# A change to a kernel

A Trainium2 kernel in Tile for eight cores. Each change is traced through the code before it is run; then its result is given, and at the end why.

## The inputs

From the reference program:

~~~python
D_MODEL = 1024
BATCH = 1
SEQ = 1024
DEPTH = 1
HEAD_DIM = 64
BRANCH_WIDTH = D_MODEL // 2
A_GROUPS = ((128, 1), (512, 4), (2048, 16))
A_HEADS = BRANCH_WIDTH // HEAD_DIM
B_HEADS = BRANCH_WIDTH // HEAD_DIM
B_KV_HEADS = B_HEADS // 4
M_HEADS = 4
M_HEAD_DIM = BRANCH_WIDTH // M_HEADS
N_MEM = 256
GRID_W = 64
ROPE_THETA = 10000.0
Q_BLOCK = 128
NORM_EPS = 1e-6
NEG_INF = -1e30
N_BRANCHES = 3
A_QKV = 3 * len(A_GROUPS) * A_HEADS * HEAD_DIM
B_Q = B_HEADS * HEAD_DIM
B_KV = B_KV_HEADS * HEAD_DIM
M_Q = M_HEADS * M_HEAD_DIM
SPLIT_SIZES = (A_QKV, B_Q, B_KV, B_KV, M_Q, BRANCH_WIDTH, BRANCH_WIDTH, BRANCH_WIDTH, N_BRANCHES * D_MODEL)
IN_WIDTH = A_QKV + B_Q + 2 * B_KV + M_Q + 3 * BRANCH_WIDTH + N_BRANCHES * D_MODEL
kernel_name = 'hybrid_dilated_axial_memory_block'
_drawn_inputs = setup_float32
def setup_float32(seed: int = 0) -> dict:
    key = jax.random.key(0)
    ks = jax.random.split(key, 16)
    nrm = jax.random.normal
    f32 = jnp.float32
    return {
        'x': nrm(ks[0], (BATCH, SEQ, D_MODEL), f32),
        'mem': nrm(ks[1], (BATCH, N_MEM, D_MODEL), f32),
        'g_pre': 1.0 + 0.05 * nrm(ks[2], (DEPTH, D_MODEL), f32),
        'w_in': nrm(ks[3], (DEPTH, D_MODEL, IN_WIDTH), f32) * D_MODEL ** -0.5,
        'b_merge': 0.1 * nrm(ks[4], (DEPTH, N_BRANCHES * D_MODEL), f32),
        'q_norm': 1.0 + 0.05 * nrm(ks[5], (DEPTH, HEAD_DIM), f32),
        'k_norm': 1.0 + 0.05 * nrm(ks[6], (DEPTH, HEAD_DIM), f32),
        'g_mem': 1.0 + 0.05 * nrm(ks[7], (DEPTH, D_MODEL), f32),
        'w_mem_kv': nrm(ks[8], (DEPTH, D_MODEL, 2 * M_Q), f32) * D_MODEL ** -0.5,
        'w_br_a': nrm(ks[9], (DEPTH, BRANCH_WIDTH, D_MODEL), f32) * BRANCH_WIDTH ** -0.5,
        'w_br_b': nrm(ks[10], (DEPTH, BRANCH_WIDTH, D_MODEL), f32) * BRANCH_WIDTH ** -0.5,
        'w_br_m': nrm(ks[11], (DEPTH, BRANCH_WIDTH, D_MODEL), f32) * BRANCH_WIDTH ** -0.5,
        'w_out': nrm(ks[12], (DEPTH, D_MODEL, D_MODEL), f32) * D_MODEL ** -0.5,
        'g_post': 1.0 + 0.05 * nrm(ks[13], (DEPTH, D_MODEL), f32),
    }
def setup_float32(seed=0):
    import zlib
    import numpy as np
    out = dict(_drawn_inputs(seed))
    spreads = {}
    factors = {'q_norm': 10.486, 'k_norm': 3.782, 'g_mem': 8.0, 'w_br_a': 5.11}
    for name, (base, spread) in spreads.items():
        noise = np.random.default_rng([zlib.crc32(name.encode()), seed]).standard_normal(out[name].shape)
        drawn = base * np.exp(spread * noise) if base else spread * noise
        out[name] = __import__('jax').numpy.asarray(drawn.astype(out[name].dtype))
    for name, factor in factors.items():
        out[name] = (out[name] * factor).astype(out[name].dtype)
    return out
def setup_inputs():
    return {k: jnp.asarray(v).astype(jnp.bfloat16) for k, v in setup_float32(0).items()}
~~~

## The kernel

This version passes the check below. Parts that the changes do not touch are left out, as marked.

~~~python
import numpy as np
import ml_dtypes
import concourse.bass as bass
from concourse import mybir
from concourse.libnrt import PhysicalAddress
from concourse.replica_groups import get_dma_mask_from_physical, logical_to_physical_core_id
BF = mybir.dt.bfloat16
F32 = mybir.dt.float32
ACTF = mybir.ActivationFunctionType
ALU = mybir.AluOpType
AX = mybir.AxisListType
NEG = -1e30
EPS = 1e-6
RG = [list(range(8))]
def input_shard_spec():
    return {}
def _tables():
    s = np.arange(1024).astype(np.float64)
    invA = 10000.0 ** (-np.arange(32) * 2.0 / 64)
    angA = s[None, :] * invA[:, None]
    cA = np.concatenate([np.cos(angA)] * 4, 0)
    sA = np.concatenate([-np.sin(angA), np.sin(angA)] * 2, 0)
# ... lines 23 to 25 left out
    cB = np.concatenate([np.cos(angB)] * 4, 0)
    sB = np.concatenate([-np.sin(angB), np.sin(angB)] * 2, 0)
    ident = np.eye(128)
    rot = np.zeros((128, 128))
    for m in range(128):
        b, d = divmod(m, 64)
        rot[b * 64 + (d + 32) % 64, m] = 1.0
    ones64 = np.zeros((128, 128))
    ones64[:64, :64] = 1 / 64
    ones64[64:, 64:] = 1 / 64
    gp = np.zeros((128, 128))
    for m in range(128):
        blk, d = divmod(m, 64)
        b, a, c = d // 32, (d % 32) // 16, d % 16
        gp[blk * 64 + a * 32 + b * 16 + c, m] = 1.0
    gpr = gp @ rot
    p = np.arange(128)
    m0 = [np.where(np.abs(p[:, None] - (np.arange(256)[None] + o)) <= 64, 0.0, NEG) for o in (0, -64, -128)]
    m1 = [np.where(np.abs(128 * h + p[:, None] - (64 * h + np.arange(192)[None])) <= 64, 0.0, NEG) for h in range(2)]
    e1 = [(p[:, None] == 32 * u + p[None] // 4).astype(float) for u in range(4)]
    e2 = [(p[:, None] == 64 * ((p[None] % 16) // 8) + 8 * t + p[None] // 16).astype(float) for t in range(8)]
    q1 = np.where(np.repeat(np.arange(4), 2)[None] == (p[:, None] % 4), 0.0, NEG)
    q1 = np.concatenate([q1] * 4, 1)
    q2 = np.where(np.arange(8)[None] == (p[:, None] % 8), 0.0, NEG)
    q2 = np.concatenate([q2] * 8, 1)
    f = lambda a: np.ascontiguousarray(np.concatenate(a, 1).astype(ml_dtypes.bfloat16))
    return f([ident, rot, ones64, gp, gpr]), f([cB, sB]), f([cA, sA]), f(m0 + m1 + e1 + e2 + [q1, q2])
def kernel(tc, ins, outs):
    nc = tc.nc
# ... lines 55 to 57 left out
    with ExitStack() as ctx:
        cp = ctx.enter_context(tc.sbuf_pool(name="const", bufs=1))
        wk = ctx.enter_context(tc.sbuf_pool(name="work", bufs=2))
        ps = ctx.enter_context(tc.psum_pool(name="ps", bufs=2))
# ... lines 62 to 64 left out
        half = pid % 2
# ... lines 66 to 68 left out
        xall = cp.tile([128, 8, 1024], BF, name="xall", tag="xy")
        xt = [xall[:, T, :] for T in range(8)]
        cs = cp.tile([128, 640], BF, name="cs")
# ... lines 72 to 75 left out
        ident, rotm, ones64, gp, gpr = [cs[:, i * 128:(i + 1) * 128] for i in range(5)]
        gpre = cp.tile([128, 8], BF, name="gpre")
        nc.gpsimd.dma_start(out=gpre[:], in_=ins["g_pre"][0].rearrange("(k p) -> p k", p=128))
        gmem = cp.tile([128, 8], BF, name="gmem")
        nc.gpsimd.dma_start(out=gmem[:], in_=ins["g_mem"][0].rearrange("(k p) -> p k", p=128))
        gqk = cp.tile([128, 1], BF, name="gqk")
        nc.gpsimd.dma_start(out=gqk[0:64, :], in_=ins["q_norm"][0].rearrange("(p o) -> p o", o=1))
        nc.gpsimd.dma_start(out=gqk[64:128, :], in_=ins["k_norm"][0].rearrange("(p o) -> p o", o=1))
        bmg = cp.tile([128, 24], BF, name="bmg")
        nc.gpsimd.dma_start(out=bmg[:], in_=ins["b_merge"][0].rearrange("(k p) -> p k", p=128))
        wqkB = cp.tile([128, 8, 128], BF, name="wqkB", tag="r0")
        nc.sync.dma_start(out=wqkB[:, :, 0:64], in_=kp(w_in[:, bass.ds(pid * 64 + 4608, 64)]))
        nc.sync.dma_start(out=wqkB[:, :, 64:128], in_=kp(w_in[:, bass.ds(kvh * 64 + 5120, 64)]))
        cbB = cp.tile([128, 2048], BF, name="cbB")
        nc.sync.dma_start(out=cbB[:], in_=tabs[1][:, :])
        cB, sB = cbB[:, 0:1024], cbB[:, 1024:2048]
        wqA = cp.tile([128, 8, 3, 64], BF, name="wqA", tag="r1")
        wkA = cp.tile([128, 8, 3, 64], BF, name="wkA", tag="r2")
        for t, off in ((wqA, 0), (wkA, 1536)):
            for g in range(3):
                nc.sync.dma_start(out=t[:, :, g, :], in_=kp(w_in[:, bass.ds(pid * 64 + off + g * 512, 64)]))
        cbA = cp.tile([128, 2048], BF, name="cbA")
        nc.sync.dma_start(out=cbA[:], in_=tabs[2][:, :])
        cA, sA = cbA[:, 0:1024], cbA[:, 1024:2048]
        wv = cp.tile([128, 8, 4, 64], BF, name="wv", tag="r3")
        for i, off in enumerate((3072, None, 3584, 4096)):
            src = w_in[:, bass.ds(pid * 64 + off, 64)] if off is not None else w_in[:, bass.ds(kvh * 64 + 5248, 64)]
            nc.sync.dma_start(out=wv[:, :, i, :], in_=kp(src))
        cbM = cp.tile([128, 768 + 384 + 1536 + 96], BF, name="cbM")
        nc.sync.dma_start(out=cbM[:], in_=tabs[3][:, :])
        mk0 = [cbM[:, i * 256:(i + 1) * 256] for i in range(3)]
        mk1 = [cbM[:, 768 + i * 192:768 + (i + 1) * 192] for i in range(2)]
        e1 = [cbM[:, 1152 + i * 128:1152 + (i + 1) * 128] for i in range(4)]
        e2 = [cbM[:, 1664 + i * 128:1664 + (i + 1) * 128] for i in range(8)]
        q12 = cbM[:, 2688:2784]
        mem2 = cp.tile([128, 2, 1024], BF, name="mem2", tag="r4")
        nc.sync.dma_start(out=mem2[:], in_=ins["mem"][0].rearrange("(i p) d -> p i d", p=128))
        wkm = cp.tile([128, 8, 2, 128], BF, name="wkm")
        w_mkv = ins["w_mem_kv"][0]
        for j in range(2):
            nc.sync.dma_start(out=wkm[:, :, j, :], in_=kp(w_mkv[:, bass.ds(hm * 128 + 512 * j, 128)]))
        wmq = cp.tile([128, 8, 128], BF, name="wmq")
        nc.sync.dma_start(out=wmq[:], in_=kp(w_in[:, bass.ds(hm * 128 + 5376, 128)]))
        NCH = 5
        wtiles = []
        xy2 = []
        def chunk_dma(i, t):
            if i < 9:
                nc.sync.dma_start(out=t, in_=kp(w_in[:, 5888 + 512 * i:5888 + 512 * (i + 1)]))
            elif i < 11:
                c = slice(512 * (i - 9), 512 * (i - 8))
                nc.sync.dma_start(out=t[0:64], in_=ins["w_br_a"][0].rearrange("(r p) c -> p r c", p=64)[:, :, c])
                nc.sync.dma_start(out=t[64:128], in_=ins["w_br_b"][0].rearrange("(r p) c -> p r c", p=64)[:, :, c])
            elif i == 11:
                nc.sync.dma_start(out=t.rearrange("p k c -> p (k c)").rearrange("p (k c) -> p k c", k=4), in_=kp(ins["w_br_m"][0]))
            else:
                c = slice(512 * (i - 12), 512 * (i - 11))
                nc.sync.dma_start(out=t, in_=kp(ins["w_out"][0][:, c]))
        def prefetch(n=1):
            for _ in range(n):
# ... lines 136 to 138 left out
                if i in (NCH, NCH + 1):
                    if not xy2:
                        xy2.append(cp.tile([128, 2, 8, 512], BF, name="wxy", tag="xy"))
                    t = xy2[0][:, i - NCH]
                else:
                    t = wk.tile([128, 8, 512], BF, name="wch", bufs=NCH)[:]
                chunk_dma(i, t)
                wtiles.append(t)
        epst = cp.tile([128, 1], F32, name="epst")
        nc.vector.memset(epst[:], EPS)
        onet = cp.tile([128, 1], F32, name="onet")
        nc.vector.memset(onet[:], 1.0)
        def rstd_of(ssq, n, tag, w=1):
            ln = wk.tile([128, w], F32, name="ln" + tag)
            nc.scalar.activation(ln[:], ssq, ACTF.Ln, bias=epst[:], scale=1.0 / n)
            r = wk.tile([128, w], F32, name="rs" + tag)
            nc.scalar.activation(r[:], ln[:], ACTF.Exp, scale=-0.5)
            return r
        def norm_rows(t, dve, tag):
            ssq = wk.tile([128, 1], F32, name="ssq" + tag, bufs=4)
            junk = wk.tile([128, 1024], BF, name="junk" + ("d" if dve else "a"), bufs=1)
            if dve:
                nc.vector.tensor_tensor_reduce(out=junk[:], in0=t, in1=t, scale=1.0, scalar=0.0,
                                               op0=ALU.mult, op1=ALU.add, accum_out=ssq[:])
            else:
                nc.scalar.activation(junk[:], t, ACTF.Square, accum_out=ssq[:])
            r = rstd_of(ssq[:], 1024, tag)
            nc.vector.tensor_scalar(out=t, in0=t, scalar1=r[:], scalar2=None, op0=ALU.mult)
            return t
        gpre32 = cp.tile([128, 8], F32, name="gpre32")
        nc.gpsimd.tensor_copy(gpre32[:], gpre[:])
        gmem32 = cp.tile([128, 8], F32, name="gmem32")
        nc.gpsimd.tensor_copy(gmem32[:], gmem[:])
        hT = cp.tile([128, 8, 1024], BF, name="hT")
        for hf in range(2):
            xs = [norm_rows(xt[4 * hf + i], i % 2 == 1, "x") for i in range(4)]
            for k in range(8):
                pt = ps.tile([128, 512], BF, name="pt", tag=("mm", "s", "st")[k % 3])
# ... lines 177 to 183 left out
        hO = cp.tile([128, 8, 128], BF, name="hO")
        prefetch(NCH + 2)
        xo = cp.tile([128, 1024], BF, name="xo")
        nc.sync.dma_start(out=xo[:], in_=ins["x"][0, bass.ds(pid * 128, 128), :])
        gpost = cp.tile([128, 1024], BF, name="gpost")
        nc.sync.dma_start(out=gpost[:], in_=ins["g_post"][0:1, :].broadcast_to([128, 1024]))
        def projT(wf, n0, width, out_sb, eng):
            p = ps.tile([128, 512], F32, name="pj", tag="mm")
            for k in range(8):
                nc.tensor.matmul(p[:, 0:width], wf(k), hT[:, k, n0:n0 + width], start=k == 0, stop=k == 7)
            if eng == "a":
                nc.scalar.copy(out_sb, p[:, 0:width])
            else:
                nc.vector.tensor_copy(out_sb, p[:, 0:width])
        gps = ps.tile([128, 2], F32, name="gps", tag="mm")
        nc.tensor.matmul(gps[:, 0:1], gp, gqk[:], start=True, stop=True, skip_group_check=True)
        nc.tensor.matmul(gps[:, 1:2], gpr, gqk[:], start=False, stop=True, skip_group_check=True)
        gq2 = cp.tile([128, 2], F32, name="gq2")
        nc.vector.tensor_copy(gq2[:], gps[:])
        nc.vector.tensor_scalar(out=cB, in0=cB, scalar1=gq2[:, 0:1], scalar2=None, op0=ALU.mult)
        nc.vector.tensor_scalar(out=sB, in0=sB, scalar1=gq2[:, 1:2], scalar2=None, op0=ALU.mult)
        QB = cp.tile([65, 1024], BF, name="QB")
        KB = cp.tile([65, 1024], BF, name="KB")
        nc.gpsimd.memset(KB[64:65, :], 1.0)
        QA = cp.tile([65, 3, 1024], BF, name="QA")
        KA = cp.tile([65, 3, 1024], BF, name="KA")
        nc.gpsimd.memset(KA[64:65, :, :], 1.0)
        pa2 = cp.tile([128, 8, 2, 64], BF, name="pa2", tag="r5")
        nc.gpsimd.memset(pa2[:], 0.0)
        def rope(wf, C, S, normed, dsts, eng):
            q = wk.tile([128, 1024], BF, name="ropeq")
            for n in range(2):
                projT(wf, n * 512, 512, q[:, n * 512:(n + 1) * 512], eng)
            t1 = wk.tile([128, 1024], BF, name="ropet1")
            nc.vector.tensor_mul(t1[:], q[:], C)
            t2 = wk.tile([128, 1024], BF, name="ropet2")
            for n in range(2):
                sl = slice(n * 512, (n + 1) * 512)
                pr = ps.tile([128, 512], F32, name="pr", tag="st")
                nc.tensor.matmul(pr[:], rotm, q[:, sl], start=True, stop=True)
                nc.vector.tensor_mul(t2[:, sl], pr[:], S[:, sl])
            if normed:
                sq = wk.tile([128, 1024], BF, name="sq", tag="junkd", bufs=1)
                nc.gpsimd.tensor_mul(sq[:], q[:], q[:])
                rst = wk.tile([128, 1024], BF, name="rst", bufs=1)
                lnt = wk.tile([128, 1024], F32, name="lnt", tag="f32t", bufs=1)
                for n in range(2):
                    sl = slice(n * 512, (n + 1) * 512)
                    pm = ps.tile([128, 512], F32, name="pm", tag="mm")
                    nc.tensor.matmul(pm[:], ones64, sq[:, sl], start=True, stop=True)
                    nc.scalar.activation(lnt[:, sl], pm[:], ACTF.Ln, bias=epst[:], scale=1.0)
                nc.scalar.activation(rst[:], lnt[:], ACTF.Exp, scale=-0.5)
                nc.vector.tensor_add(t1[:], t1[:], t2[:])
                nc.vector.tensor_mul(dsts[0], t1[0:64], rst[0:64])
                nc.vector.tensor_mul(dsts[1], t1[64:128], rst[64:128])
            else:
                nc.vector.tensor_add(dsts[0], t1[0:64], t2[0:64])
                nc.gpsimd.tensor_add(dsts[1], t1[64:128], t2[64:128])
        wqkB2 = cp.tile([128, 8, 128], BF, name="wqkB2", tag="r7")
        for h in range(2):
            for b in range(2):
                nc.gpsimd.tensor_copy(
                    wqkB2[:, :, h * 64 + b * 32:h * 64 + b * 32 + 32].rearrange("p k (a c) -> p k a c", a=2),
                    wqkB[:, :, h * 64:(h + 1) * 64].rearrange("p k (a b c) -> p k b a c", a=2, b=2)[:, :, b])
        rope(lambda k: wqkB2[:, k, :], cB, sB, True, (QB[0:64, :], KB[0:64, :]), "a")
        def m_row(m, dst):
            for n in range(2):
                r = ps.tile([128, 512], F32, name="mrow", tag="s")
                for i in range(4):
                    T = 4 * n + i
                    nc.tensor.matmul(r[64:65, i * 128:(i + 1) * 128], m[:, T:T + 1], ident,
                                     start=i == 0, stop=True, skip_group_check=True)
                nc.vector.tensor_copy(dst[:, n * 512:(n + 1) * 512], r[64:65, :])
        wqk2 = cp.tile([128, 8, 2, 64], BF, name="wqk2", tag="r6")
        nc.gpsimd.tensor_copy(wqk2[:, :, 0, :], wqA[:, :, 2, :])
        nc.gpsimd.tensor_copy(wqk2[:, :, 1, :], wkA[:, :, 2, :])
        rope(lambda k: wqA[:, k, 0:2, :], cA, sA, False, (QA[0:64, 0, :], QA[0:64, 1, :]), "a")
        rope(lambda k: wkA[:, k, 0:2, :], cA, sA, False, (KA[0:64, 0, :], KA[0:64, 1, :]), "a")
        rope(lambda k: wqk2[:, k, :, :], cA, sA, False, (QA[0:64, 2, :], KA[0:64, 2, :]), "a")
        VA = cp.tile([128, 3, 8, 128], BF, name="VA")
        nc.gpsimd.memset(VA[:, :, :, 64:128], 1.0)
        VB = cp.tile([128, 8, 128], BF, name="VB")
        nc.gpsimd.memset(VB[:, :, 0:64], 1.0)
        for t in range(0, 8, 2):
            pv = ps.tile([128, 2, 128], F32, name="pv1", tag="mm")
            for i in range(2):
                for k in range(8):
                    nc.tensor.matmul(pv[:, i, :], hT[:, k, (t + i) * 128:(t + i + 1) * 128], wv[:, k, 0:2, :],
                                     start=k == 0 and i == 0, stop=k == 7, skip_group_check=True)
            nc.vector.tensor_copy(VA[:, 0, t:t + 2, 0:64], pv[:, :, 0:64])
            nc.scalar.copy(VB[:, t:t + 2, 64:128], pv[:, :, 64:128])
        VT = cp.tile([128, 1024], BF, name="VT")
        for n in range(2):
            projT(lambda k: wv[:, k, 2:4, :], n * 512, 512, VT[:, n * 512:(n + 1) * 512], "v")
        for g in (1, 2):
            pv = ps.tile([128, 8, 64], F32, name="pv0", tag="mm")
            for t in range(8):
                if g == 1:
                    o = (t // 2) + 512 * (t % 2)
                    nc.tensor.matmul(pv[:, t, :], VT[0:64, o:o + 509:4], ident[0:64, 0:64],
                                     start=t == 0, stop=True, skip_group_check=True)
                else:
                    for b in range(2):
                        nc.tensor.matmul(pv[64 * b:64 * b + 64, t, :], VT[64:128, t + 8 * b::16], ident[64:128, 64:128],
                                         start=t == 0, stop=True, skip_group_check=True)
            if g == 1:
                nc.vector.tensor_copy(VA[:, g, :, 0:64], pv[:])
            else:
                nc.scalar.copy(VA[:, g, :, 0:64], pv[:])
        mB2 = cp.tile([128, 8, 2], F32, name="mB2")
        mB = cp.tile([128, 8], BF, name="mB")
        for T in range(8):
            for n in range(2):
                s = ps.tile([128, 512], F32, name="sB_", tag="s")
                nc.tensor.matmul(s[:], QB[0:64, T * 128:(T + 1) * 128],
                                 KB[0:64, n * 512:(n + 1) * 512], start=True, stop=True)
                nc.vector.tensor_reduce(mB2[:, T, n:n + 1], s[:], AX.X, ALU.max)
        nc.vector.tensor_reduce(mB[:], mB2[:], AX.X, ALU.max, negate=True)
        m_row(mB, QB[64:65, :])
        w0 = [min(max(128 * t - 64, 0), 768) for t in range(8)]
        mi0 = [0] + [1] * 6 + [2]
        tl0 = lambda X, n, t: X[0:n, 0, t * 128:(t + 1) * 128]
        wn0 = lambda X, n, t: X[0:n, 0, w0[t]:w0[t] + 256]
        tl1 = lambda X, n, t: X[0:n, 1, (t // 2) + 512 * (t % 2):(t // 2) + 512 * (t % 2) + 509:4]
        wn1 = lambda X, n, t: X[0:n, 1, (t // 2) + 256 * (t % 2):(t // 2) + 256 * (t % 2) + 765:4]
        tl2 = lambda X, n, t, b: X[0:n, 2, t + 8 * b::16]
        m0 = cp.tile([128, 8], F32, name="m0")
        m1 = cp.tile([128, 8], F32, name="m1")
        jk = wk.tile([128, 256], BF, name="jk", bufs=1)
        for g, tl, wn, mk, w, mo in ((0, tl0, wn0, lambda t: mk0[mi0[t]], 256, m0), (1, tl1, wn1, lambda t: mk1[t % 2], 192, m1)):
            for tp in range(4):
                s = ps.tile([128, 2, 256], F32, name="sA0", tag="s")
                for i in range(2):
                    t = 2 * tp + i
                    nc.tensor.matmul(s[:, i, 0:w], tl(QA, 64, t), wn(KA, 64, t), start=i == 0, stop=True, skip_group_check=True)
                for i in range(2):
# ... lines 320 to 322 left out
        s = ps.tile([128, 8, 64], F32, name="sA2", tag="s")
# ... lines 324 to 327 left out
        mb12 = cp.tile([128, 16], BF, name="mb12")
        nc.vector.tensor_copy(mb12[:, 0:8], m1[:])
        nc.vector.tensor_reduce(mb12[:, 8:16], s[:], AX.X, ALU.max)
        pq = ps.tile([128, 96], F32, name="pq", tag="s")
# ... lines 332 to 335 left out
        pqm = cp.tile([128, 96], F32, name="pqm")
        nc.vector.tensor_add(pqm[:], pq[:], q12)
        mn = cp.tile([128, 2, 8], F32, name="mn")
        nc.vector.tensor_reduce(mn[:, 0, :].rearrange("p (h u) -> p h u", h=2),
                                pqm[:, 0:32].rearrange("p (u r h) -> p h u r", u=4, r=4), AX.X, ALU.max)
        nc.vector.tensor_reduce(mn[:, 1, :], pqm[:, 32:96].rearrange("p (t j) -> p t j", t=8), AX.X, ALU.max)
        mj = cp.tile([128, 8], F32, name="mj")
        nc.vector.tensor_max(mj[:], mn[:, 0, :], mn[:, 1, :])
        nc.vector.tensor_max(mj[:], mj[:], m0[:])
        mA = cp.tile([128, 8], BF, name="mA")
        nc.vector.tensor_scalar(out=mA[:], in0=mj[:], scalar1=-1.0, scalar2=None, op0=ALU.mult)
        m_row(mA, QA[64:65, 0, :])
        nc.gpsimd.tensor_copy(QA[64:65, 1, :], QA[64:65, 0, :])
        nc.gpsimd.tensor_copy(QA[64:65, 2, :], QA[64:65, 0, :])
        memT = cp.tile([128, 8, 256], BF, name="memT")
        ms = [norm_rows(mem2[:, i, :], i == 1, "m") for i in range(2)]
        for k in range(8):
            pt = ps.tile([128, 256], BF, name="ptm", tag="mm")
            for i in range(2):
                nc.tensor.transpose(pt[:, i * 128:(i + 1) * 128], ms[i][:, k * 128:(k + 1) * 128], ident)
            nc.vector.tensor_scalar(out=memT[:, k, :], in0=pt[:], scalar1=gmem32[:, k:k + 1], scalar2=None, op0=ALU.mult)
        kmT = cp.tile([128, 256], BF, name="kmT")
        p = ps.tile([128, 256], F32, name="pkm", tag="mm")
        for k in range(8):
            nc.tensor.matmul(p[:], wkm[:, k, 0, :], memT[:, k, :], start=k == 0, stop=k == 7)
        nc.vector.tensor_copy(kmT[:], p[:])
        vm = cp.tile([128, 2, 128], BF, name="vm")
        p = ps.tile([128, 2, 128], F32, name="pvm", tag="mm")
        for i in range(2):
            for k in range(8):
                nc.tensor.matmul(p[:, i, :], memT[:, k, i * 128:(i + 1) * 128], wkm[:, k, 1, :], start=k == 0, stop=k == 7)
        nc.vector.tensor_copy(vm[:], p[:])
        mqT = cp.tile([128, 512], BF, name="mqT")
        p = ps.tile([128, 512], F32, name="pmq", tag="mm")
        for k in range(8):
            nc.tensor.matmul(p[:], wmq[:, k, :], hT[:, k, bass.ds(half * 512, 512)], start=k == 0, stop=k == 7)
        nc.scalar.copy(mqT[:], p[:])
        oAB = cp.tile([128, 1024], BF, name="oAB")
        recvAB = cp.tile([128, 8, 128], BF, name="recvAB")
        recvM = cp.tile([128, 8, 128], BF, name="recvM")
        def normalize(o, num, den, dst, w):
            rc = wk.tile([128, w], F32, name="nrc", tag="f32t", bufs=1)
            nc.scalar.activation(rc[num, :], o[den, :], ACTF.Ln)
            nc.scalar.activation(rc[num, :], rc[num, :], ACTF.Exp, scale=-1.0)
            nc.vector.tensor_mul(dst, o[num, :], rc[num, :])
        def a2a(dst, src, stream):
            with tc.collective(replica_groups=RG, shared_outs=[dst], sems=1, stream=stream) as cc:
                (r,) = cc.sems
                inc = cc.remote_dma_broadcast_einops(dst, src, remote_sem=r, rearrange="R p S c -> S p R c")
                cc.wait_inc(r, inc, acquire=[dst])
        oB = pso.tile([128, 1024], F32, name="oB", tag="o")
        for kt in range(8):
            for n in range(2):
                sl = slice(n * 512, (n + 1) * 512)
                st = ps.tile([128, 512], F32, name="st", tag="st")
                nc.tensor.matmul(st[:], KB[:, kt * 128:(kt + 1) * 128], QB[:, sl], start=True, stop=True)
                pb = wk.tile([128, 512], BF, name="pb", bufs=4)
# ... lines 393 to 396 left out
        mM = cp.tile([128, 4], F32, name="mM")
        for j in range(2):
            s = ps.tile([128, 2, 256], F32, name="sM", tag="s")
# ... lines 400 to 402 left out
        dg = cp.tile([128, 4, 128], BF, name="dg")
        for i in range(4):
            nc.vector.tensor_scalar(out=dg[:, i, :], in0=ident, scalar1=mM[:, i:i + 1], scalar2=None, op0=ALU.mult)
        onesb = cp.tile([128, 128], BF, name="onesb")
        nc.gpsimd.memset(onesb[:], 1.0)
        om = pso.tile([128, 2, 512], F32, name="om", tag="o")
        sc_m = 128 ** -0.5
        for kt in range(2):
            st = ps.tile([128, 512], F32, name="stM", tag="st")
            nc.tensor.matmul(st[:], kmT[:, kt * 128:(kt + 1) * 128], mqT[:], start=True, stop=False)
            nc.tensor.matmul(st[:], onesb[:], dg[:].rearrange("p i c -> p (i c)"), start=False, stop=True)
            pb = wk.tile([128, 512], BF, name="pb", bufs=4)
# ... lines 415 to 417 left out
        rcm = wk.tile([128, 512], F32, name="rcM", tag="f32t", bufs=1)
        nc.scalar.activation(rcm[:], om[:, 1, :], ACTF.Ln)
        nc.scalar.activation(rcm[:], rcm[:], ACTF.Exp, scale=-1.0)
        oM = cp.tile([128, 2, 512], BF, name="oM")
        nc.vector.tensor_mul(oM[:, 0, :], om[:, 0, :], rcm[:])
        nc.vector.tensor_copy(oM[:, 1, :], oM[:, 0, :])
        a2a(recvM[:], oM[:].rearrange("p h (q c) -> p (h q) c", q=4), "m")
        oA = pso.tile([128, 1024], F32, name="oA", tag="o")
        started = set()
        def pvmm(bank, out, lhsT, rhs):
            nc.tensor.matmul(out, lhsT, rhs, start=bank not in started, stop=True, skip_group_check=True)
            started.add(bank)
        for tp in range(4):
            st = ps.tile([128, 2, 256], F32, name="stA", tag="st")
            for i in range(2):
                t = 2 * tp + i
                nc.tensor.matmul(st[:, i, :], tl0(KA, 65, t), wn0(QA, 65, t), start=i == 0, stop=False, skip_group_check=True)
                nc.tensor.matmul(st[:, i, :], ident, mk0[mi0[t]], start=False, stop=True, skip_group_check=True)
            pa = wk.tile([128, 2, 256], BF, name="pa", bufs=4)
            nc.scalar.activation(pa[:], st[:], ACTF.Exp, scale=0.125)
            for i in range(2):
                t = 2 * tp + i
                lo, hi = w0[t], w0[t] + 256
                for b in range(2):
                    x0, x1 = max(lo, 512 * b), min(hi, 512 * b + 512)
                    if x1 > x0:
                        pvmm(b, oA[:, x0:x1], VA[:, 0, t, :], pa[:, i, x0 - lo:x1 - lo])
        for tp in range(4):
            st = ps.tile([128, 2, 256], F32, name="stA", tag="st")
            for i in range(2):
                t = 2 * tp + i
                nc.tensor.matmul(st[:, i, 0:192], tl1(KA, 65, t), wn1(QA, 65, t), start=i == 0, stop=False, skip_group_check=True)
                nc.tensor.matmul(st[:, i, 0:192], ident, mk1[i], start=False, stop=True, skip_group_check=True)
            pa = wk.tile([128, 2, 256], BF, name="pa", bufs=4)
            nc.scalar.activation(pa[:, :, 0:192], st[:, :, 0:192], ACTF.Exp, scale=0.125)
            for i in range(2):
                t = 2 * tp + i
                lo = 64 * i
                for b in range(2):
                    x0, x1 = max(lo, 128 * b), min(lo + 192, 128 * b + 128)
                    pvmm(b, oA[:, 4 * x0 + tp:4 * (x1 - 1) + tp + 1:4], VA[:, 1, t, :], pa[:, i, x0 - lo:x1 - lo])
        st = ps.tile([128, 8, 64], F32, name="stA2", tag="st")
        for t in range(8):
            for b in range(2):
                nc.tensor.matmul(st[64 * b:64 * b + 64, t, :], tl2(KA, 65, t, b), tl2(QA, 65, t, b),
                                 start=t == 0, stop=True, skip_group_check=True)
        for b in range(2):
            r = slice(64 * b, 64 * b + 64)
            nc.scalar.activation(pa2[r, :, b, :], st[r], ACTF.Exp, scale=0.125)
        oA2 = oA[:].rearrange("p (h l b j) -> p h j b l", h=2, b=2, j=8)
        for t in range(8):
            for h in range(2):
                pvmm(h, oA2[:, h, t], VA[:, 2, t, :], pa2[:, t, :, 32 * h:32 * h + 32])
        normalize(oA, slice(0, 64), slice(64, 128), oAB[0:64, :], 1024)
        a2a(recvAB[0:64], oAB[0:64, :].rearrange("p (S c) -> p S c", S=8), "a")
        nc.gpsimd.tensor_copy(hO[:], hT[:, :, bass.ds(pid * 128, 128)])
        nbm = cp.tile([128, 24], F32, name="nbm")
        nc.gpsimd.tensor_scalar(out=nbm[:], in0=bmg[:], scalar1=-1.0, scalar2=None, op0=ALU.mult)
        def sigmoid_exp(out, e):
            nc.scalar.activation(e, e, ACTF.Ln, bias=onet[:])
            nc.scalar.activation(out, e, ACTF.Exp, scale=-1.0)
        wg = wtiles
        gt = cp.tile([128, 12, 128], BF, name="gt", tag="r1")
        def silu(p, dst):
            e = wk.tile([128, 4, 128], F32, name="eg")
            nc.scalar.activation(e[:], p[:], ACTF.Exp, scale=-1.0)
            th = wk.tile([128, 4, 128], BF, name="th", tag="th", bufs=3)
            sigmoid_exp(th[:], e[:])
            nc.vector.tensor_mul(dst, p[:], th[:])
        px = ps.tile([128, 4, 128], F32, name="pg", tag="mm")
        py = ps.tile([128, 4, 128], F32, name="pg", tag="mm")
        for q in range(2):
            for i in range(4):
                for k in range(8):
                    for hh, (p, c) in enumerate(((px, i), (py, i)) if q == 0 else ((py, 4 + i), (px, 4 + i))):
                        nc.tensor.matmul(p[64 * hh:64 * hh + 64, i, :], wg[hh][:, k, c * 64:(c + 1) * 64], hO[:, k, :],
                                         start=k == 0 and i == 0, stop=k == 7, skip_group_check=True)
        silu(px, gt[:, 0:4, :])
        silu(py, gt[:, 4:8, :])
        prefetch(2)
        p = ps.tile([128, 4, 128], F32, name="pg", tag="mm")
# ... lines 499 to 504 left out
        mgs = [cp.tile([128, 12, 128], BF, name="mg0", tag="r2"), cp.tile([128, 12, 128], BF, name="mg1")]
        mgv = lambda q: mgs[q // 3][:, (q % 3) * 4:(q % 3) * 4 + 4, :]
        for q in range(6):
            p = ps.tile([128, 4, 128], F32, name="pmg", tag="mm")
# ... lines 509 to 512 left out
            e = wk.tile([128, 4, 128], F32, name="eg")
# ... lines 514 to 518 left out
        gAB = cp.tile([128, 8, 128], BF, name="gAB", tag="r0")
# ... lines 520 to 522 left out
        gM = cp.tile([128, 4, 128], BF, name="gM")
# ... lines 524 to 526 left out
        mT = cp.tile([128, 8, 128], BF, name="mT", tag="r7")
        wbM = wtiles[11].rearrange("p k c -> p (k c)").rearrange("p (k c) -> p k c", k=4)
        tm = []
        for q in range(2):
            p = ps.tile([128, 4, 128], F32, name="pym", tag="s")
# ... lines 532 to 535 left out
            t = wk.tile([128, 4, 128], BF, name="tym")
            nc.vector.tensor_mul(t[:], p[:], mgv(4 + q))
            tm.append(t)
        for q in range(2):
            wbAB = wtiles[9 + q]
            pa_ = ps.tile([128, 4, 128], F32, name="pya", tag="mm")
            pb_ = ps.tile([128, 4, 128], F32, name="pyb", tag="st")
# ... lines 543 to 548 left out
            ta = wk.tile([128, 4, 128], BF, name="tya", tag="th", bufs=3)
            nc.vector.tensor_mul(ta[:], pa_[:], mgv(q))
            tb = wk.tile([128, 4, 128], BF, name="tyb", tag="th", bufs=3)
# ... lines 552 to 554 left out
        po = pso.tile([128, 1024], F32, name="po", tag="o")
        ssq = wk.tile([128, 2], F32, name="ssqo")
        junk = wk.tile([128, 1024], BF, name="junka", bufs=1)
        yf = wk.tile([128, 1024], F32, name="yf", tag="f32t", bufs=1)
# ... lines 559 to 564 left out
        ss1 = wk.tile([128, 1], F32, name="ss1")
        nc.vector.tensor_add(ss1[:], ssq[:, 0:1], ssq[:, 1:2])
        r = rstd_of(ss1[:], 1024, "o")
        y = cp.tile([128, 1024], BF, name="y", tag="r6")
# ... lines 569 to 571 left out
        yall = [wk.tile([128, 4, 1024], BF, name="wch", bufs=NCH) for _ in range(2)]
        with tc.collective(replica_groups=RG, shared_outs=[t[:] for t in yall], sems=2, stream="y") as cc:
            for arm in tc.SwitchCoreId([mybir.EngineType.Pool, mybir.EngineType.SP], n=512):
                rank = arm.logical % 8
                if rank == 0:
# ... lines 577 to 582 left out
                    for n in range(2):
                        sl = slice(n * 512, (n + 1) * 512)
                        cc.wait_inc(cc.sems[n], total, acquire=[t[:, :, sl] for t in yall])
                        for j in range(2):
                            lo = 1 - j
# ... lines 588 to 598 left out
~~~

## The check

Each version is built for the chip and then run in the instruction-level simulator with its race detector on. The run must end, and the outputs must be finite and agree with the reference within bounds. A version can fail by a data race, a semaphore race, a deadlock, NaN or inf, wrong values, a read of memory that it has not written, or a refusal by the build. The simulator fills memory that was never written with NaN and refuses most reads of bytes that still belong to an earlier tile. Tile gives a tile its slot at its first write; tiles of one tag take their slots in the order in which the code first writes them, while other ready work may be reordered; a deadlock over slots is found when the kernel is built. The race detector takes semaphore waits and drains, with what follows from them, as order. Queue order serves between TensorE's matmuls and transposes, except in the row-tile case below; on another engine it does not order a compute instruction's write after an earlier compute instruction's read, whatever the distance. It also counts as data races, when nothing orders them, two engines on one PSUM bank and 32-partition quadrant, reads included; two matmuls from different row tiles of one tiling mode into one bank and quadrant; and two Pool instructions in which different Q7 cores both read or both write the same 16 partitions, the cores being counted from each operand's start partition. A wait on an engine's compute instruction covers its earlier compute instructions. Most reads of SBUF or PSUM bytes last written under another tensor's name are refused, padding included.

## Change 1, to the kernel above

~~~diff
--- before.py
+++ after.py
@@ -144,6 +144,9 @@
                     t = wk.tile([128, 8, 512], BF, name="wch", bufs=NCH)[:]
                 chunk_dma(i, t)
                 wtiles.append(t)
+        mkp = cp.tile([128, 1152], BF, name="mkp")
+        mp0 = [mkp[:, i * 256:(i + 1) * 256] for i in range(3)]
+        mp1 = [mkp[:, 768 + i * 192:768 + (i + 1) * 192] for i in range(2)]
         epst = cp.tile([128, 1], F32, name="epst")
         nc.vector.memset(epst[:], EPS)
         onet = cp.tile([128, 1], F32, name="onet")
@@ -210,42 +213,46 @@
         nc.gpsimd.memset(KA[64:65, :, :], 1.0)
         pa2 = cp.tile([128, 8, 2, 64], BF, name="pa2", tag="r5")
         nc.gpsimd.memset(pa2[:], 0.0)
-        def rope(wf, C, S, normed, dsts, eng):
+        def rope(wf, C, S, normed, dsts):
             q = wk.tile([128, 1024], BF, name="ropeq")
+            qr = wk.tile([128, 1024], BF, name="ropeqr")
+            if normed:
+                sq = wk.tile([128, 1024], BF, name="sq", tag="junkd", bufs=1)
+                lnt = wk.tile([128, 1024], F32, name="lnt", tag="f32t", bufs=1)
             for n in range(2):
-                projT(wf, n * 512, 512, q[:, n * 512:(n + 1) * 512], eng)
+                sl = slice(n * 512, (n + 1) * 512)
+                p = ps.tile([128, 512], F32, name="pj", tag="mm")
+                for k in range(8):
+                    nc.tensor.matmul(p[:], wf(k), hT[:, k, sl], start=k == 0, stop=k == 7)
+                nc.scalar.copy(q[:, sl], p[:])
+                if normed:
+                    nc.scalar.activation(sq[:, sl], p[:], ACTF.Square)
+                pr = ps.tile([128, 512], F32, name="pr", tag="st")
+                nc.tensor.matmul(pr[:], rotm, q[:, sl], start=True, stop=True)
+                nc.scalar.copy(qr[:, sl], pr[:])
+                if normed:
+                    pm = ps.tile([128, 512], F32, name="pm", tag="st")
+                    nc.tensor.matmul(pm[:], ones64, sq[:, sl], start=True, stop=True)
+                    nc.scalar.activation(lnt[:, sl], pm[:], ACTF.Ln, bias=epst[:], scale=1.0)
             t1 = wk.tile([128, 1024], BF, name="ropet1")
             nc.vector.tensor_mul(t1[:], q[:], C)
-            t2 = wk.tile([128, 1024], BF, name="ropet2")
-            for n in range(2):
-                sl = slice(n * 512, (n + 1) * 512)
-                pr = ps.tile([128, 512], F32, name="pr", tag="st")
-                nc.tensor.matmul(pr[:], rotm, q[:, sl], start=True, stop=True)
-                nc.vector.tensor_mul(t2[:, sl], pr[:], S[:, sl])
+            nc.vector.tensor_mul(qr[:], qr[:], S)
             if normed:
-                sq = wk.tile([128, 1024], BF, name="sq", tag="junkd", bufs=1)
-                nc.gpsimd.tensor_mul(sq[:], q[:], q[:])
+                nc.vector.tensor_add(t1[:], t1[:], qr[:])
                 rst = wk.tile([128, 1024], BF, name="rst", bufs=1)
-                lnt = wk.tile([128, 1024], F32, name="lnt", tag="f32t", bufs=1)
-                for n in range(2):
-                    sl = slice(n * 512, (n + 1) * 512)
-                    pm = ps.tile([128, 512], F32, name="pm", tag="mm")
-                    nc.tensor.matmul(pm[:], ones64, sq[:, sl], start=True, stop=True)
-                    nc.scalar.activation(lnt[:, sl], pm[:], ACTF.Ln, bias=epst[:], scale=1.0)
                 nc.scalar.activation(rst[:], lnt[:], ACTF.Exp, scale=-0.5)
-                nc.vector.tensor_add(t1[:], t1[:], t2[:])
                 nc.vector.tensor_mul(dsts[0], t1[0:64], rst[0:64])
                 nc.vector.tensor_mul(dsts[1], t1[64:128], rst[64:128])
             else:
-                nc.vector.tensor_add(dsts[0], t1[0:64], t2[0:64])
-                nc.gpsimd.tensor_add(dsts[1], t1[64:128], t2[64:128])
+                nc.vector.tensor_add(dsts[0], t1[0:64], qr[0:64])
+                nc.gpsimd.tensor_add(dsts[1], t1[64:128], qr[64:128])
         wqkB2 = cp.tile([128, 8, 128], BF, name="wqkB2", tag="r7")
         for h in range(2):
             for b in range(2):
                 nc.gpsimd.tensor_copy(
                     wqkB2[:, :, h * 64 + b * 32:h * 64 + b * 32 + 32].rearrange("p k (a c) -> p k a c", a=2),
                     wqkB[:, :, h * 64:(h + 1) * 64].rearrange("p k (a b c) -> p k b a c", a=2, b=2)[:, :, b])
-        rope(lambda k: wqkB2[:, k, :], cB, sB, True, (QB[0:64, :], KB[0:64, :]), "a")
+        rope(lambda k: wqkB2[:, k, :], cB, sB, True, (QB[0:64, :], KB[0:64, :]))
         def m_row(m, dst):
             for n in range(2):
                 r = ps.tile([128, 512], F32, name="mrow", tag="s")
@@ -254,12 +261,13 @@
                     nc.tensor.matmul(r[64:65, i * 128:(i + 1) * 128], m[:, T:T + 1], ident,
                                      start=i == 0, stop=True, skip_group_check=True)
                 nc.vector.tensor_copy(dst[:, n * 512:(n + 1) * 512], r[64:65, :])
+        nc.gpsimd.tensor_scalar(out=mkp[:], in0=cbM[:, 0:1152], scalar1=-NEG, scalar2=None, op0=ALU.add)
         wqk2 = cp.tile([128, 8, 2, 64], BF, name="wqk2", tag="r6")
         nc.gpsimd.tensor_copy(wqk2[:, :, 0, :], wqA[:, :, 2, :])
         nc.gpsimd.tensor_copy(wqk2[:, :, 1, :], wkA[:, :, 2, :])
-        rope(lambda k: wqA[:, k, 0:2, :], cA, sA, False, (QA[0:64, 0, :], QA[0:64, 1, :]), "a")
-        rope(lambda k: wkA[:, k, 0:2, :], cA, sA, False, (KA[0:64, 0, :], KA[0:64, 1, :]), "a")
-        rope(lambda k: wqk2[:, k, :, :], cA, sA, False, (QA[0:64, 2, :], KA[0:64, 2, :]), "a")
+        rope(lambda k: wqA[:, k, 0:2, :], cA, sA, False, (QA[0:64, 0, :], QA[0:64, 1, :]))
+        rope(lambda k: wkA[:, k, 0:2, :], cA, sA, False, (KA[0:64, 0, :], KA[0:64, 1, :]))
+        rope(lambda k: wqk2[:, k, :, :], cA, sA, False, (QA[0:64, 2, :], KA[0:64, 2, :]))
         VA = cp.tile([128, 3, 8, 128], BF, name="VA")
         nc.gpsimd.memset(VA[:, :, :, 64:128], 1.0)
         VB = cp.tile([128, 8, 128], BF, name="VB")
@@ -290,6 +298,29 @@
                 nc.vector.tensor_copy(VA[:, g, :, 0:64], pv[:])
             else:
                 nc.scalar.copy(VA[:, g, :, 0:64], pv[:])
+        memT = cp.tile([128, 8, 256], BF, name="memT")
+        ms = [norm_rows(mem2[:, i, :], i == 1, "m") for i in range(2)]
+        for k in range(8):
+            pt = ps.tile([128, 256], BF, name="ptm", tag="mm")
+            for i in range(2):
+                nc.tensor.transpose(pt[:, i * 128:(i + 1) * 128], ms[i][:, k * 128:(k + 1) * 128], ident)
+            nc.vector.tensor_scalar(out=memT[:, k, :], in0=pt[:], scalar1=gmem32[:, k:k + 1], scalar2=None, op0=ALU.mult)
+        kmT = cp.tile([128, 256], BF, name="kmT")
+        p = ps.tile([128, 256], F32, name="pkm", tag="mm")
+        for k in range(8):
+            nc.tensor.matmul(p[:], wkm[:, k, 0, :], memT[:, k, :], start=k == 0, stop=k == 7)
+        nc.vector.tensor_copy(kmT[:], p[:])
+        vm = cp.tile([128, 2, 128], BF, name="vm")
+        p = ps.tile([128, 2, 128], F32, name="pvm", tag="mm")
+        for i in range(2):
+            for k in range(8):
+                nc.tensor.matmul(p[:, i, :], memT[:, k, i * 128:(i + 1) * 128], wkm[:, k, 1, :], start=k == 0, stop=k == 7)
+        nc.vector.tensor_copy(vm[:], p[:])
+        mqT = cp.tile([128, 512], BF, name="mqT")
+        p = ps.tile([128, 512], F32, name="pmq", tag="mm")
+        for k in range(8):
+            nc.tensor.matmul(p[:], wmq[:, k, :], hT[:, k, bass.ds(half * 512, 512)], start=k == 0, stop=k == 7)
+        nc.scalar.copy(mqT[:], p[:])
         mB2 = cp.tile([128, 8, 2], F32, name="mB2")
         mB = cp.tile([128, 8], BF, name="mB")
         for T in range(8):
@@ -347,29 +378,6 @@
         m_row(mA, QA[64:65, 0, :])
         nc.gpsimd.tensor_copy(QA[64:65, 1, :], QA[64:65, 0, :])
         nc.gpsimd.tensor_copy(QA[64:65, 2, :], QA[64:65, 0, :])
-        memT = cp.tile([128, 8, 256], BF, name="memT")
-        ms = [norm_rows(mem2[:, i, :], i == 1, "m") for i in range(2)]
-        for k in range(8):
-            pt = ps.tile([128, 256], BF, name="ptm", tag="mm")
-            for i in range(2):
-                nc.tensor.transpose(pt[:, i * 128:(i + 1) * 128], ms[i][:, k * 128:(k + 1) * 128], ident)
-            nc.vector.tensor_scalar(out=memT[:, k, :], in0=pt[:], scalar1=gmem32[:, k:k + 1], scalar2=None, op0=ALU.mult)
-        kmT = cp.tile([128, 256], BF, name="kmT")
-        p = ps.tile([128, 256], F32, name="pkm", tag="mm")
-        for k in range(8):
-            nc.tensor.matmul(p[:], wkm[:, k, 0, :], memT[:, k, :], start=k == 0, stop=k == 7)
-        nc.vector.tensor_copy(kmT[:], p[:])
-        vm = cp.tile([128, 2, 128], BF, name="vm")
-        p = ps.tile([128, 2, 128], F32, name="pvm", tag="mm")
-        for i in range(2):
-            for k in range(8):
-                nc.tensor.matmul(p[:, i, :], memT[:, k, i * 128:(i + 1) * 128], wkm[:, k, 1, :], start=k == 0, stop=k == 7)
-        nc.vector.tensor_copy(vm[:], p[:])
-        mqT = cp.tile([128, 512], BF, name="mqT")
-        p = ps.tile([128, 512], F32, name="pmq", tag="mm")
-        for k in range(8):
-            nc.tensor.matmul(p[:], wmq[:, k, :], hT[:, k, bass.ds(half * 512, 512)], start=k == 0, stop=k == 7)
-        nc.scalar.copy(mqT[:], p[:])
         oAB = cp.tile([128, 1024], BF, name="oAB")
         recvAB = cp.tile([128, 8, 128], BF, name="recvAB")
         recvM = cp.tile([128, 8, 128], BF, name="recvM")
@@ -427,35 +435,29 @@
         def pvmm(bank, out, lhsT, rhs):
             nc.tensor.matmul(out, lhsT, rhs, start=bank not in started, stop=True, skip_group_check=True)
             started.add(bank)
-        for tp in range(4):
-            st = ps.tile([128, 2, 256], F32, name="stA", tag="st")
-            for i in range(2):
-                t = 2 * tp + i
-                nc.tensor.matmul(st[:, i, :], tl0(KA, 65, t), wn0(QA, 65, t), start=i == 0, stop=False, skip_group_check=True)
-                nc.tensor.matmul(st[:, i, :], ident, mk0[mi0[t]], start=False, stop=True, skip_group_check=True)
-            pa = wk.tile([128, 2, 256], BF, name="pa", bufs=4)
-            nc.scalar.activation(pa[:], st[:], ACTF.Exp, scale=0.125)
-            for i in range(2):
-                t = 2 * tp + i
-                lo, hi = w0[t], w0[t] + 256
-                for b in range(2):
-                    x0, x1 = max(lo, 512 * b), min(hi, 512 * b + 512)
-                    if x1 > x0:
-                        pvmm(b, oA[:, x0:x1], VA[:, 0, t, :], pa[:, i, x0 - lo:x1 - lo])
-        for tp in range(4):
-            st = ps.tile([128, 2, 256], F32, name="stA", tag="st")
-            for i in range(2):
-                t = 2 * tp + i
-                nc.tensor.matmul(st[:, i, 0:192], tl1(KA, 65, t), wn1(QA, 65, t), start=i == 0, stop=False, skip_group_check=True)
-                nc.tensor.matmul(st[:, i, 0:192], ident, mk1[i], start=False, stop=True, skip_group_check=True)
-            pa = wk.tile([128, 2, 256], BF, name="pa", bufs=4)
-            nc.scalar.activation(pa[:, :, 0:192], st[:, :, 0:192], ACTF.Exp, scale=0.125)
-            for i in range(2):
-                t = 2 * tp + i
-                lo = 64 * i
-                for b in range(2):
-                    x0, x1 = max(lo, 128 * b), min(lo + 192, 128 * b + 128)
-                    pvmm(b, oA[:, 4 * x0 + tp:4 * (x1 - 1) + tp + 1:4], VA[:, 1, t, :], pa[:, i, x0 - lo:x1 - lo])
+        for g, tl, wn, w in ((0, tl0, wn0, 256), (1, tl1, wn1, 192)):
+            for tp in range(4):
+                st = ps.tile([128, 2, 256], F32, name="stA", tag="st")
+                pa = wk.tile([128, 2, 256], BF, name="pa", bufs=4)
+                for i in range(2):
+                    nc.tensor.matmul(st[:, i, 0:w], tl(KA, 65, 2 * tp + i), wn(QA, 65, 2 * tp + i),
+                                     start=i == 0, stop=True, skip_group_check=True)
+                nc.scalar.activation(pa[:, :, 0:w], st[:, :, 0:w], ACTF.Exp, scale=0.125)
+                for i in range(2):
+                    t = 2 * tp + i
+                    mk = mp0[mi0[t]] if g == 0 else mp1[i]
+                    nc.gpsimd.tensor_tensor(out=pa[:, i, 0:w], in0=pa[:, i, 0:w], in1=mk, op=ALU.min)
+                    for b in range(2):
+                        if g == 0:
+                            lo = w0[t]
+                            x0, x1 = max(lo, 512 * b), min(lo + 256, 512 * b + 512)
+                            o = oA[:, x0:x1]
+                        else:
+                            lo = 64 * i
+                            x0, x1 = max(lo, 128 * b), min(lo + 192, 128 * b + 128)
+                            o = oA[:, 4 * x0 + tp:4 * (x1 - 1) + tp + 1:4]
+                        if x1 > x0:
+                            pvmm(b, o, VA[:, g, t, :], pa[:, i, x0 - lo:x1 - lo])
         st = ps.tile([128, 8, 64], F32, name="stA2", tag="st")
         for t in range(8):
             for b in range(2):
@@ -481,9 +483,10 @@
         def silu(p, dst):
             e = wk.tile([128, 4, 128], F32, name="eg")
             nc.scalar.activation(e[:], p[:], ACTF.Exp, scale=-1.0)
+            nc.scalar.copy(dst, p[:])
             th = wk.tile([128, 4, 128], BF, name="th", tag="th", bufs=3)
             sigmoid_exp(th[:], e[:])
-            nc.vector.tensor_mul(dst, p[:], th[:])
+            nc.gpsimd.tensor_mul(dst, dst, th[:])
         px = ps.tile([128, 4, 128], F32, name="pg", tag="mm")
         py = ps.tile([128, 4, 128], F32, name="pg", tag="mm")
         for q in range(2):
~~~

### Trace

1. Hunks in order.
- (a) New `mkp` [128,1152] bf16 in `cp`, with views `mp0` and `mp1`.
- (b) `rope` rewritten: `qr`, `sq` (tag `junkd`), `lnt` (tag `f32t`), PSUM tags `mm` and `st`; ACT copies and squares.
- (c) Pool `tensor_scalar` fills `mkp` from `cbM[:, 0:1152]` by adding `-NEG`; calls to `rope` lose an argument.
- (d) The memory block (`memT`, `kmT`, `vm`, `mqT`) moves ahead of `mB2`.
- (e) Branch A groups 0 and 1: mask matmuls removed; Pool `min` of `pa` with `mkp` after Exp.
- (f) `silu`: ACT copy into `dst`, Pool multiply.

2. Hunk (b), PSUM. For n=0, `p` takes one `mm` slot, is read by `nc.scalar.copy` and, when normed, by the Square. `pr` and `pm` take the two `st` slots; ACT reads each. For n=1 a second `mm` slot is used, and the `st` slots are reused after the two ACT reads. Each tile is 512 fp32, one bank. No tile needs a later one to be released first, so slot waits point backwards only.

3. Hunk (b), values. `sq` is now the square of the fp32 PSUM value rather than of the rounded `q`, a rounding difference. `qr` holds rot(q) in bf16, then `nc.vector.tensor_mul(qr[:], qr[:], S)` works in place on identical patterns, with two inputs both starting at partition 0. `t1 + qr` equals the old `t1 + t2` to rounding. `rst` reads all 1024 columns of `lnt`, and both halves were written by the Ln calls. `sq` takes the `junkd` slot after the DVE norm's junk; `lnt` is the first `f32t` tile in a call. Only four calls occur, and one is normed. The output adds keep their partition starts, for the Pool add 64 in and 0 out. Values hold here.

4. Hunk (d). Inputs of the moved block include `mem2`, `gmem32`, `wkm`, `wmq` and `hT`, each named and written above the new place. `norm_rows` for i=1 reuses `junkd` after `sq`, whose last reader is the `ones64` matmul inside the first `rope`. `ptm` cycles the two `mm` slots, and each is read by a DVE multiply. `kmT`, `vm` and `mqT` are read only later. The move changes timing alone.

5. Hunk (f). `gt[:, 0:4, :]` is written by ACT from PSUM, then Pool reads and writes it in SBUF with `th`, so Pool touches no PSUM. `dst` loses some precision by rounding to bf16 first. Could `px` be released too early? Both its readers are ACT instructions, and Tile ties release to all accessors. Closed.

6. Hunk (e), mechanics. `pa` has four slots; Exp writes 0:w, Pool rewrites each `i` row in place over 128 partitions, and `pvmm` reads `x0 - lo : x1 - lo`. For g=0, tp=0: t=0, lo=0, only b=0 gives columns 0:256. A middle trip, t=4: lo=448, b=0 gives 448:512, b=1 gives 512:704. The last, t=7: lo=768, b=1 gives 768:1024. For g=1, i=1: lo=64, b=0 gives 64:128, b=1 gives 128:256. These match the removed loops. The start flag per bank still comes from `started`; each `st` tile starts its bank at i=0, and i=1 writes disjoint columns. Pool operands are SBUF bf16 and both start at partition 0, so each core keeps its own 16 partitions.

7. Hunk (a) and (c), coverage. `cbM` columns are `m0` (3 x 256 = 768), then `m1` (2 x 192 = 384), together 1152. `mp0` and `mp1` index the same offsets as `mk0` and `mk1`. The Pool op writes every byte of `mkp` before any `min` reads it. Growth is 2304 bytes in `cp`, against unchanged totals elsewhere since `ropeqr` takes the size of `ropet2`.

8. Are the values of `mkp` what `min` needs: large where allowed, zero where masked? The allowed entry is 0 + 1e30, about 1e30, and `min` leaves the weight alone. The masked entry is read from `cbM`, which is BF, and `f` casts by `.astype(ml_dtypes.bfloat16)`. 2^99 = 6.338253e29, so 1e30 = 1.577722 x 2^99. With 7 mantissa bits, 1.577722 x 128 = 201.95 rounds to 202, giving 1.578125 x 2^99 = 1.0002556e30. The stored mask is therefore -1.0002556e30.

9. What does the Pool add yield? `scalar1=-NEG` is the Python float 1e30. The Trainium skill's GPSIMD engine reference says ordinary elementwise work there computes in fp32. It is a scalar immediate and nothing in the line narrows it to bf16; fp32 1e30 is within about 1e-7 of 1e30. The sum is 1e30 - 1.0002556e30 = -2.56e26. That is far above fp32 resolution at 1e30 (about 7.6e22), so it does not vanish, and bf16 stores it easily. Masked entries of `mkp` are about -2.56e26, not 0.

10. Follow it onward. `min(pa, -2.56e26)` returns -2.56e26 for every masked pair. At g=0, t=0, `mi0[0]=0`: the mask is `abs(p - j) <= 64`, so query 0 has keys 65 to 127 masked, 63 of them. `VA[:, 0, t, 64:128]` is 1.0, so rows 64:128 of `oA` column 0 receive about 63 x -2.56e26 = -1.6e28. Valid weights cannot offset that unless they reach 1e26; the row shift by the maximum, taken over allowed pairs, keeps those at about 1 or below. The old form added -1e30 before Exp, where the rounding of the constant was harmless.

11. `normalize` then does `nc.scalar.activation(rc[num, :], o[den, :], ACTF.Ln)` on about -3.2e28, since group 1 adds as much again at column 0. The logarithm of a negative number is NaN in the real function. The Trainium skill does not give the Ln table's result for negative inputs. Were Ln finite instead, the outputs would be wrong.

12. Weighing. `rope`, the move, `silu`, the indices and the slots close. The masked constant is certain on every schedule and data-independent: a negative denominator enters Ln. The forecast is NaN on the way, with finite wrong values as the lesser alternative. A pass would need 1e30 to be rounded to bf16 before the add, which no printed line does. `_tables` and `prefetch` have lines left out, but the cast and the mask definitions are printed.

Verdict before the run: it produces NaN or inf (chance of passing: 4 in 100).

### Result

The version was refused by the build.

~~~text
   AssertionError: tensor_tensor on nc.gpsimd: min with in0 dt.bfloat16, in1 dt.bfloat16 and out dt.bfloat16 has no Pool-engine datapath: with a floating-point out the Pool engine runs only pow, or add, subtract and mult on floating-point inputs (neuron-cc: NCC_IBIR766 "the Pool engine only supports pow/add/subtract/mult for float TensorTensor", or NCC_IXCG966 / NCC_IXCG083 when in0 is a 32- or 64-bit integer); use nc.vector.tensor_tensor
~~~

## Trying a fix

The message says that nc.gpsimd.tensor_tensor has no Pool datapath for min with bf16 inputs and output: only pow, add, subtract and mult run there. The one printed line that asks for it is the min of pa with mk, added in hunk (e). A repair that keeps the min needs an engine that has it; nc.vector does. Steps 8 to 10 also hold: cbM stores -202 x 2^92 while scalar1 is 1e30, so mkp's masked entries are -2.56e26. The addend must be NEG rounded to bf16, so the sum is exactly 0. Finally, mkp's 2304 bytes are new in a kernel whose printed tiles already nearly fill SBUF; mem2's slot r4, 4096 bytes, is free after the moved memory block.

~~~diff
--- before.py
+++ after.py
@@ -145,5 +145,5 @@
                 chunk_dma(i, t)
                 wtiles.append(t)
-        mkp = cp.tile([128, 1152], BF, name="mkp")
+        mkp = cp.tile([128, 1152], BF, name="mkp", tag="r4")
         mp0 = [mkp[:, i * 256:(i + 1) * 256] for i in range(3)]
         mp1 = [mkp[:, 768 + i * 192:768 + (i + 1) * 192] for i in range(2)]
@@ -262,5 +262,4 @@
                                      start=i == 0, stop=True, skip_group_check=True)
                 nc.vector.tensor_copy(dst[:, n * 512:(n + 1) * 512], r[64:65, :])
-        nc.gpsimd.tensor_scalar(out=mkp[:], in0=cbM[:, 0:1152], scalar1=-NEG, scalar2=None, op0=ALU.add)
         wqk2 = cp.tile([128, 8, 2, 64], BF, name="wqk2", tag="r6")
         nc.gpsimd.tensor_copy(wqk2[:, :, 0, :], wqA[:, :, 2, :])
@@ -322,4 +321,5 @@
             nc.tensor.matmul(p[:], wmq[:, k, :], hT[:, k, bass.ds(half * 512, 512)], start=k == 0, stop=k == 7)
         nc.scalar.copy(mqT[:], p[:])
+        nc.gpsimd.tensor_scalar(out=mkp[:], in0=cbM[:, 0:1152], scalar1=-float(ml_dtypes.bfloat16(NEG)), scalar2=None, op0=ALU.add)
         mB2 = cp.tile([128, 8, 2], F32, name="mB2")
         mB = cp.tile([128, 8], BF, name="mB")
@@ -447,5 +447,5 @@
                     t = 2 * tp + i
                     mk = mp0[mi0[t]] if g == 0 else mp1[i]
-                    nc.gpsimd.tensor_tensor(out=pa[:, i, 0:w], in0=pa[:, i, 0:w], in1=mk, op=ALU.min)
+                    nc.vector.tensor_tensor(out=pa[:, i, 0:w], in0=pa[:, i, 0:w], in1=mk, op=ALU.min)
                     for b in range(2):
                         if g == 0:
~~~

The Vector engine takes min, and both inputs start at partition 0. Masked entries become exactly 0 and allowed ones stay near 1e30, so denominators are positive. The printed tiles sum to roughly 212,000 of about 212,800 bytes; sharing r4 adds none. The new risk is that slot: mkp waits for the memory transposes, which precede its write and need nothing from it. A left-out tile of tag r4, or another fault behind the refusal, remains possible but seems unlikely. Chance of passing: 83 in 100.

The patched version passed the check.

The pass confirms that the Vector `min`, the rounded constant and the `r4` slot hold together in the simulator; the patched version was not run on a chip. No run tested the constant or the slot alone, so neither the NaN nor a shortage of SBUF without the shared slot was shown, and the space total is an estimate from printed tiles. The addend in the patch is minus the rounded `NEG`, not `NEG` rounded as the text above the patch words it. The patch cures the Pool `min` and the constant. It gives up the masking on Pool.

## Why change 1 failed

The rule comes from the message: for a floating-point output, the operation and the input dtypes decide whether Pool can run a two-tensor instruction, and the build applies this before any value exists. Before the change the printed Pool instructions on two tensors were `tensor_mul` and `tensor_add`, and TensorE added the mask ahead of Exp.

A second rule decides the constant: a mask stored in bf16 cancels to exactly 0 only against an addend of the same magnitude as the stored value.

On a chip. The build refuses this version, so no program exists and nothing reaches a chip.

The trace in hindsight. Step 6 missed the refusal. All that it checks of the `min` operands is "Pool operands are SBUF bf16 and both start at partition 0", which covers memory, dtype and partitions but never asks whether Pool has `min` for two bf16 tensors. The change's own line shows the engine and the operation, and it was a new combination to test against the builder's rule.

Step 12 then forecast NaN, with wrong values as the alternative, though the build refuses the version before anything runs. Its condition for a pass, that 1e30 be rounded to bf16 before the add, was also not enough, since the `min` line would still be refused.

Steps 8 to 10 recount correctly. The patched version changes that constant too, but no run reached the old one.

To carry over. When a change moves a two-tensor elementwise operation onto Pool, check the operation together with its dtypes against what Pool tensor_tensor supports (for float output: pow, and add, subtract and mult on floating-point inputs) before tracing values.
